# A change to a kernel

A Trainium2 kernel in raw Bass. Each change is traced through the code before it is run; then its result is given, and at the end why.

## The inputs

From the reference program:

~~~python
D_MODEL = 1024
BATCH = 1
SEQ = 256
DEPTH = 2
N_HEADS = 16
HEAD_DIM = D_MODEL // N_HEADS
N_MIXERS = 2
GRID_W = 64
NA_ROWS = 8
NA_COLS = 16
DIL_GROUPS = ((128, 1), (512, 4), (2048, 16))
N_GROUPS = len(DIL_GROUPS)
BAND_BLOCK = 128
D_FF = -(-8 * D_MODEL // (3 * 256)) * 256
RMS_EPS = 1e-6
NEG_INF = -1e30
N_A_LAYERS = (DEPTH + 1) // 2
N_B_LAYERS = DEPTH // 2
DEPTH_2 = 1
CTX_LEN = 256
N_MOD = 6
ADA_SCALE = 0.5
LN_EPS = 1e-5
DN_ALPHA = (2 * DEPTH_2) ** 0.25
DN_BETA = (8 * DEPTH_2) ** -0.25
SSD_HEADS = 8
SSD_HEAD_DIM = 64
SSD_INNER = SSD_HEADS * SSD_HEAD_DIM
SSD_GROUPS = 2
SSD_STATE = 128
SSD_CONV = 3
SSD_CHUNK = 128
SSD_XBC = SSD_INNER + 2 * SSD_GROUPS * SSD_STATE
RWKV_HEADS = 4
RWKV_HEAD_DIM = 64
RWKV_WIDTH = RWKV_HEADS * RWKV_HEAD_DIM
RWKV_DECAY_LORA = 64
RWKV_ICLR_LORA = 64
RWKV_GATE_LORA = 128
RWKV_COLS = 3 * RWKV_WIDTH + 2 * RWKV_DECAY_LORA + 2 * RWKV_ICLR_LORA + RWKV_GATE_LORA
RWKV_LNX_EPS = 64e-5
GLA_HEADS = 4
GLA_KEY_DIM = 32
def setup_inputs(seed=0):
    out = dict(first_inputs(seed))
    for name, value in second_inputs(seed + 1).items():
        if name != "x":
            out[name + "_2"] = value
    return out
def setup_inputs(seed=0):
    import zlib
    import numpy as np
    out = dict(_drawn_inputs(seed))
    spreads = {}
    factors = {'ctx_2': 16.051,
     'c_ctx_2': 5.481,
     'ada_b_2': 2.754,
     'ssd_conv_b_2': 56.67,
     'ssd_dt_bias_2': 37.24,
     'ssd_a_log_2': 30.752,
     'ssd_d_2': 170.854,
     'ssd_norm_w_2': 45.488,
     'rwkv_mu_2': 3.347,
     'rwkv_w0_2': 11.426,
     'rwkv_w2_2': 58.982,
     'rwkv_a0_2': 8.0,
     'rwkv_a2_2': 7.732,
     'rwkv_kk_2': 200.0,
     'rwkv_ka_2': 6.956,
     'rwkv_rk_2': 5.953,
     'rwkv_lnx_w_2': 200.0,
     'rwkv_lnx_b_2': 200.0,
     'gla_gu_2': 17.46,
     'gla_gb_2': 24.003,
     'gla_norm_w_2': 200.0,
     'ln2_b_2': 2.804}
    for name, (base, spread) in spreads.items():
        noise = np.random.default_rng([zlib.crc32(name.encode()), seed]).standard_normal(out[name].shape)
        drawn = base * np.exp(spread * noise) if base else spread * noise
        out[name] = jnp.asarray(drawn.astype(out[name].dtype))
    for name, factor in factors.items():
        out[name] = (out[name] * factor).astype(out[name].dtype)
    return out
~~~

## The kernel

This version passes the check below. Parts that the changes do not touch are left out, as marked.

~~~python
from contextlib import ExitStack
import numpy as np
import concourse.bass as bass
from concourse import mybir
F32 = mybir.dt.float32
F32R = mybir.dt.float32r
I32 = mybir.dt.int32
BF16 = mybir.dt.bfloat16
ALU = mybir.AluOpType
ACT = mybir.ActivationFunctionType
X = mybir.AxisListType.X
P = 128
# ... lines 13 to 16 left out
NT = SEQ // P
# ... lines 18 to 20 left out
HD = 64
# ... lines 22 to 98 left out
SECOND_USE = {
# ... lines 100 to 106 left out
    "spare_rows": ("gl_sums", 2), "mx_up": ("gl_lev", 14), "mx_hid": ("gl_q_n", 14), "mx_silu": ("gl_k_n", 14),
# ... lines 108 to 114 left out
def constants():
# ... lines 116 to 169 left out
    for d in range(2):
        own = [fm[9 * d + 2], fm[9 * d + 1], p == i] + fm[9 * d + 3:9 * d + 9]
        blocks += [m.reshape(P, 2, HD)[np.arange(P), np.arange(P) // HD] for m in own]
    blocks = np.concatenate([m.astype(np.float32) for m in blocks], 1)
    fm = np.concatenate([fm[0], fm[9]], 1).astype(np.float32)
    own = np.arange(SEQ) % 64
    tok = 4 * own + np.arange(SEQ) // 64
# ... lines 177 to 193 left out
def program(nc, d, out, names):
    ctx = ExitStack()
    sems = {}
    def S(name):
        name = SECOND_USE.get(name, (name, 0))[0]
        if name not in sems:
            sems[name] = ctx.enter_context(nc.semaphore(name))
        return sems[name]
    def at(name, n):
        return S(name), SECOND_USE.get(name, (name, 0))[1] + n
# ... lines 204 to 808 left out
    def dil_pe(pe):
# ... lines 810 to 833 left out
        def scores(q):
# ... lines 835 to 843 left out
            for k in range(2):
                for y in range(2):
                    for x in range(2):
                        r, o = slice(HD * x, HD * x + HD), (x + y) % 2
                        own = slice(t * P + HD * o, t * P + HD * o + HD)
                        g = 1 + (k + o) % 2
                        ins = pe.matmul(psum[HD * o:HD * o + HD, 2 * (q % 2) + x, SEQ + HD * k:SEQ + HD * k + HD],
                                        qt[r, g, hp, own], kt[r, g, hp, own], start=True, stop=True)
# ... lines 852 to 1943 left out
    spare = aT.rearrange("p a b -> p (a b)")
    rk_mask = spare[:, 0:1152].rearrange("p (d n i) -> p d n i", d=2, n=9)
    ur = [spare[:, 1152 + 256 * q:1408 + 256 * q] for q in range(2)]
    st = [spare[:, 1664 + 128 * q:1792 + 128 * q].rearrange("p (a i) -> p a i", a=2) for q in range(2)]
    faded = [hid.rearrange("p a b -> p (a b)")[:, 128 * q:128 * q + 128].rearrange("p (a i) -> p a i", a=2) for q in range(2)]
    bon = spare[:, 1920:1928].rearrange("p (t h) -> p t h", t=NT)
# ... lines 1950 to 2419 left out
    def y_lo_pair(k):
        return y_lo[k // 2][:, 2 * (k % 2):2 * (k % 2) + 2, :]
    def out_turn_pe(pe, k, b):
        if k == 2:
            pe.wait_ge(S("o_T"), 2)
        for j, c in enumerate(OUT_PAIRS[k]):
            for t in range(NT):
                ins = pe.transpose(bank(b, P, j * SEQ + t * P), xn[:, t, c * P:(c + 1) * P], ident)
        ins.then_inc(S("o_turned"), 1)
    def out_w_act(act, i, h):
        n, at_h = W_OUT + i, slice(1024 * h, 1024 * h + 1024)
        act.wait_ge(S(f"slot_loaded{n % SLOTS}"), 16 * (n // SLOTS + 1))
        act.activation(out_hi[i][:, 0, at_h], ring[:, n % SLOTS, at_h], ACT.Copy).then_inc(S("w_hi"), 1)
    def out_turned_act(act, k, b):
        c = OUT_PAIRS[k][0]
        act.wait_ge(S("o_turned"), k + 1)
        act.activation(y_hi[:, c:c + 2, :], bank(b).rearrange("p (c s) -> p c s", c=2), ACT.Copy).then_inc(S("o_T"), 1)
        if k == 2:
            act.wait_ge(S("x_split"), X_NO["wo2"] + 1)
        if k < 3:
            act.activation(y_plain[k % 2], bank(b), ACT.Copy).then_inc(S("o_T"), 1)
    def out_early_act(act):
        for h in range(2):
            out_w_act(act, 0, h)
        act.wait_ge(S("rk_T"), 4 * LEVELS)
        beside = iter([(i, h) for i in range(1, 4) for h in range(2)])
        for k in range(7):
            fade_act(act, k)
            if k < 3:
                out_turned_act(act, k, 3 + k % 2)
            for i, h in (next(beside, (4, 0)) for _ in range(1 if k < 3 else 2)):
                if i < 4:
                    out_w_act(act, i, h)
    def out_early_pool(pool):
        def lo(i):
            n = W_OUT + i
            pool.wait_ge(S("w_hi"), W_BASE + 2 * i + 2)
            pool.tensor_tensor(out_lo[i][:, 0, :], ring[:, n % SLOTS, :], out_hi_f[i][:, 0, :], ALU.subtract
                               ).then_inc(S("w_split"), 1)
        lo(0)
        for k in range(3):
            c = OUT_PAIRS[k][0]
            pool.wait_ge(S("o_T"), 2 * k + 2)
            pool.tensor_tensor(y_lo_pair(k), y_plain[k % 2].rearrange("p (c s) -> p c s", c=2), y_hi_f[:, c:c + 2, :],
                               ALU.subtract).then_inc(S("x_split"), 1)
        for i in range(1, 4):
            lo(i)
    def wo_part(pe, i, t, pairs, first, last):
        w = [a[:, 0, :].rearrange("p (c w) -> p c w", c=KC) for a in (out_hi[i], out_lo[i])]
        o, tok = banks(4 + 2 * t, 2)[:, 256 * i:256 * i + 256], slice(t * P, (t + 1) * P)
        for k in pairs:
            for m, c in enumerate(OUT_PAIRS[k]):
                ins = split_product(pe, o, (y_hi[:, c, tok], y_lo_pair(k)[:, m, tok]), [a[:, c, :] for a in w],
                                    first and i % 2 == 0 and (k, m) == (0, 0), last and m == 1, skip_group_check=True)
        return ins
    def wo_pe(pe):
        pe.wait_ge(S("rk_bonus"), 3)
        pe.wait_ge(S("x_split"), X_NO["wo2"] + 3)
        for i in range(4):
            pe.wait_ge(S("w_split"), W_BASE + i + 1)
            wo_part(pe, i, 0, (0, 1, 2), True, False)
        pe.wait_ge(S("rk_kr"), 3)
        out_turn_pe(pe, 3, 1)
        wo_part(pe, 0, 1, (0, 1, 2), True, False)
        pe.wait_ge(S("x_split"), X_NO["wo2"] + 4)
        for i in range(4):
            ins = wo_part(pe, i, 0, (3,), False, True)
        ins.then_inc(S("rows_first"), 1)
        for i in range(1, 4):
            wo_part(pe, i, 1, (0, 1, 2), True, False)
        for i in range(4):
            wo_part(pe, i, 1, (3,), False, True).then_inc(S("item_used"), 1)
    def wo_act(act):
        out_turned_act(act, 3, 1)
        ln_load(act, 0)
        act.dma_start(router_w, d["router_w_2"][0].rearrange("(p c) e -> p c e", p=P)).then_inc(S("router_in"), 16)
    def wo_dve(dve):
        c = OUT_PAIRS[3][0]
        dve.wait_ge(S("o_T"), 7)
        dve.tensor_tensor(y_lo_pair(3), bank(1).rearrange("p (c s) -> p c s", c=2), y_hi_f[:, c:c + 2, :],
# ... lines 2500 to 2508 stand in the diff
    xr_lo_f, xr_lo = both("xr_lo", top[0] + NT * D, NT * KC, P)
    top[0] += 2 * NT * D
    xg = alloc(2, KC, 2 * P)
    ln_w = [xg.rearrange("p a b c -> p (a b c)")[:, 0:D], aT.rearrange("p a b -> p (a b)")[:, 0:D]]
    ln_b = [xg.rearrange("p a b c -> p (a b c)")[:, D:2 * D], aT.rearrange("p a b -> p (a b)")[:, D:2 * D]]
    one_hot_at = top[0]
    one_hot_f, one_hot = zip(*(both(f"one_hot{q}", one_hot_at + q * 512, NT, 2 * P) for q in range(2)))
    slot_is = [mem[:, one_hot_at + 256 * q:one_hot_at + 256 * (q + 1)].bitcast(BF16).rearrange(
        "p (x t j) -> p x t j", x=2, t=NT) for q in range(2)]
    top[0] = one_hot_at + 1024
    rows_at = [top[0], hid_at, rwkv_bottom, rwkv_bottom + D]
    x_in_rows = [[mem[:, a:a + D] for a in rows_at[2 * q:2 * q + 2]] for q in range(2)]
    top[0] += D
    x_rows = nc.dram_tensor("x_rows", (SEQ, D), F32).ap()
    set_at = (ring_at, MEM - 6 * SLOT)
    assert top[0] <= set_at[1]
    w_up = [[mem[:, a + 2 * SLOT * x:a + 2 * SLOT * (x + 1)].rearrange("p (a c n) -> p a c n", a=2, c=KC)
             for x in range(2)] for a in set_at]
    w_down = [[mem[:, a + SLOT * (4 + x):a + SLOT * (5 + x)].rearrange("p (c n) -> p c n", c=2) for x in range(2)]
              for a in set_at]
    w_rows = [[mem[:, a + SLOT * q:a + SLOT * (q + 1)] for q in range(6)] for a in set_at]
    y = xn
    y_rows = nc.dram_tensor("y_rows", ((EXPERTS + SPARES) * OWN, D), F32).ap()
    taken_at = ([rwkv_bottom + n * D for n in range(4)]
                + [rwkv_bottom + 2 * NT * D + n * D for n in range(2)] + [base_top + 128 + n * D for n in range(2)]
                + [set_at[0] + n * D for n in range(8)])
    taken = [mem[:, a:a + D] for a in taken_at]
    def round_of(r, t):
        return [(7 - 2 * r - m, taken[4 * r + 2 * t + m]) for m in range(2)]
    def taken_done(r, t):
        return f"y_taken{(5 * t, 1, 2, 3 + t)[r]}"
    sil = gain_b[:, 0:256]
    hid_tok = gain_b[:, 256:512]
    hid_T = gain_b[:, 512:768].rearrange("p (c j) -> p c j", c=2)
    top[0] = base_top + (27312 - 25080)
    router_w = vrow[:, 0:KC * EXPERTS].rearrange("p (c e) -> p c e", c=KC)
    scores = alloc(NT, EXPERTS)
    sel = alloc(NT, EXPERTS)
    picked = alloc(NT, EXPERTS)
    g8 = alloc(NT, EGROUPS, 8)
    gr = alloc(NT, 64)
    g_eq = alloc(NT, 64)
    gate = alloc(NT, EXPERTS)
    place = alloc(NT, EXPERTS)
    gateT = alloc(SEQ)
    placeT = alloc(SEQ)
    spare_place = alloc(NT, SPARES)
    spare_gate = alloc(NT, SPARES)
    spare_of = alloc(SPARES)
    spare_less = alloc(SPARES)
    spare_row = alloc(SPARES, dt=I32)
    slot_at = alloc(2 * BATCHES, dt=I32)
    slot_to = alloc(2 * BATCHES, dt=I32)
    slot_none = alloc(2)
    PLAIN = 4
    FILLS = (SPARES + EXPERTS) * OWN // 256
    tok_code = alloc(NT // 2, dt=BF16)
    gs = alloc(NT, EGROUPS)
    g_in = alloc(NT, EGROUPS)
    g_out = alloc(NT, EGROUPS)
    t8 = alloc(NT, 8)
    w_sum = alloc(NT)
    spare_n = alloc(4)
    first_row = gr[:, 1, :]
    out_row = sel
    row8 = alloc(NT, TOP_K)
    row8_at = alloc(NT, TOP_K, dt=I32)
    gate8 = alloc(NT, TOP_K)
    hit = gr[:, 0, :]
    own_row = g_eq[:, 0, :]
    assert top[0] <= base_top + (29360 - 25080), top[0]
    def ln_load(act, k):
        for dst, n in ((ln_w[k], f"ln{k + 1}_w_2"), (ln_b[k], f"ln{k + 1}_b_2")):
            act.dma_start(dst, d[n].to_broadcast([P, D])).then_inc(S("ln_rows"), 16)
    def out_ln_act(act):
        root_table(act)
        for t in range(NT):
            act.wait_ge(S("row_var"), 1 + t)
            act.activation(stat[:, 1, t:t + 1], stat[:, 0, 2 * t + 1:2 * t + 2], ACT.Sqrt, bias=ln_eps
                           ).then_inc(S("row_root"), 1)
# ... lines 2589 to 2672 left out
    def router_dve(dve):
# ... lines 2674 to 2680 left out
        for t in range(NT):
            other, own = bc(gs[:, t, :], 1, 8), bc(gs[:, t, :], 2, 8)
            r3, e3 = (a[:, t, :].rearrange("p (g o) -> p g o", g=8) for a in (gr, g_eq))
            link(dve, "dve", dve.tensor_tensor(r3, other, own, ALU.is_gt))
            link(dve, "dve", dve.tensor_tensor(e3, other, own, ALU.is_equal))
# ... lines 2686 to 2815 left out
        for t in range(NT):
            link(dve, "dve", dve.max(row8[:, t, :], out_row[:, t, :]))
            link(dve, "dve", dve.tensor_tensor(hit, picked[:, t, :], C("rank1"), ALU.mult))
            link(dve, "dve", dve.max(t8[:, t, :], hit))
        link(dve, "dve", dve.scalar_tensor_tensor(t8, t8, float(-KEY), row8, ALU.mult, ALU.add))
        dve.tensor_scalar(row8_at, t8, -1.0, None, ALU.add).then_inc(S("row8_at"), 1)
    def gate_dve(dve, n):
        for t in range(NT):
            link(dve, "dve", dve.scalar_tensor_tensor(hit, out_row[:, t, :], row8[:, t, n:n + 1], gate[:, t, :],
                                                      ALU.is_equal, ALU.mult))
            link(dve, "dve", dve.tensor_reduce(gate8[:, t, n:n + 1], hit, X, ALU.add))
    def pair_cols(k, own, spare):
        kind, n = PAIRS[k]
        return (own if kind == "own" else spare)[:, :, 2 * n:2 * n + 2]
    def expert(w, e):
        return w[0, e].rearrange("(p c) n -> p (c n)", p=P)
    def moe_sp(sp):
        sp.wait_ge(*at("item_used", MOE))
        for q, n in ((0, "sh_w1_2"), (1, "sh_w3_2")):
            sp.dma_start(w_rows[1][q], d[n][0].rearrange("(p c) n -> p (c n)", p=P)).then_inc(S("sh_up_in"), 16)
        sp.dma_start(w_rows[1][4], d["sh_w2_2"][0].rearrange("(p c) n -> p (c n)", p=P)).then_inc(S("sh_down_in"), 16)
        def up_rows(k, n, xs):
            for x in xs:
                for m, w in enumerate(("exp_w1_2", "exp_w3_2")):
                    sp.dma_start(w_rows[k % 2][2 * x + m], expert(d[w], 2 * n + x)).then_inc(S(f"up_in{k % 2}"), 16)
        def down_rows(k, n, xs):
            for x in xs:
                sp.dma_start(w_rows[k % 2][4 + x], expert(d["exp_w2_2"], 2 * n + x)).then_inc(S(f"down_in{k % 2}"), 16)
        for k, (kind, n) in enumerate(PAIRS + [("end", 0)]):
            if k == 1:
                up_rows(k, n, [1])
                down_rows(k, n, [1])
                sp.wait_ge(*at("sh_up", 2))
                up_rows(k, n, [0])
                sp.wait_ge(*at("sh_down", 1))
                down_rows(k, n, [0])
                continue
            if kind == "own":
                if k >= 2:
                    sp.wait_ge(*at("mx_up", k - 1))
                up_rows(k, n, range(2))
            if k == 0:
                down_rows(k, n, range(2))
            elif k >= 3 and PAIRS[k - 1][0] == "own":
                sp.wait_ge(*at("mx_y", k - 2))
                down_rows(k - 1, PAIRS[k - 1][1], range(2))
    def moe_pool(pool):
        def fetch(dst, w, s, done):
            rows = d[w][0].rearrange("e (p c) n -> (e p) (c n)", p=P)
            pool.indirect_dma_start(dst, None, rows, bass.IndirectOffsetOnAxis(ap=spare_row[:, s:s + 1], axis=0),
                                    bounds_check=EXPERTS * P - 1, oob_is_err=False).then_inc(S(done), 16)
        def fetch_up(k, n):
            pool.wait_ge(*at("mx_up", k - 1))
            for x in range(2):
                for m, w in enumerate(("exp_w1_2", "exp_w3_2")):
                    fetch(w_rows[k % 2][2 * x + m], w, 2 * n + x, "spare_up_in")
        def fetch_down(k, n):
            pool.wait_ge(*at("mx_y", k - 1))
            for x in range(2):
                fetch(w_rows[k % 2][4 + x], "exp_w2_2", 2 * n + x, "spare_down_in")
        def rows(b):
            pool.wait_ge(*at("slot_at", b - 1))
            if b > 2:
                pool.wait_ge(*at("x_gathered", 4 * (b - 1)))
            for x in range(2):
                pool.indirect_dma_start(x_in_rows[b % 2][x], None, x_rows, bass.IndirectOffsetOnAxis(
                    ap=slot_at[:, 2 * b + x:2 * b + x + 1], axis=0), bounds_check=SEQ - 1, oob_is_err=False
                    ).then_inc(S(f"x_rows{b % 2}"), 16)
        pool.wait_ge(*at("sh_down", 1))
        for x in range(2):
            ins = pool.memset(x_in_rows[0][x], 0.0)
        link(pool, "pool", ins)
        pool.wait_ge(*at("x_saved", 16))
        pool.wait_ge(*at("spare_rows", 3))
        for k, (kind, n) in enumerate(PAIRS):
            if kind == "spare":
                fetch_up(k, n)
            if k > 2 and PAIRS[k - 1][0] == "spare":
                fetch_down(k - 1, PAIRS[k - 1][1])
            if k and k % 2 == 0 and k // 2 + 1 < BATCHES:
# ... lines 2896 to 2902 stand in the diff
                                bounds_check=(SPARES + EXPERTS) * OWN - 1, oob_is_err=False
                                ).then_inc(S(f"y_put{k % 2}"), 16)
    def after(eng, name, n):
        if n > 0:
            eng.wait_ge(*at(name, n))
    def gather_pe(pe, b, u):
        q = b % 2
        if u == 0 and b < 2:
            pe.wait_ge(*at("one_hot", 2 * b + 2))
        elif u == 0:
            pe.wait_ge(*at(f"x_rows{q}", 32 * (b // 2)))
        n = 4 * b + u
        if n >= 2:
            pe.wait_ge(*at("xg", 2 * (n - 1)))
        if b >= 2:
            for i in range(2):
                for x in range(2):
                    ins = pe.transpose(bank((3, 2)[u % 2], P, 256 * i + P * x),
                                       x_in_rows[q][x].rearrange("p (i c) -> p c i", c=KC)[:, 2 * u + i, :], ident)
            ins.then_inc(S("x_gathered"), 1)
            return
        for i in range(2):
            for t in range(NT):
                for m, rows in enumerate((xr_hi, xr_lo)):
                    ins = pe.matmul(bank((3, 2)[u % 2], 256, 256 * i), rows[:, t * KC + 2 * u + i, :], one_hot[q][:, t, :],
                                    start=t == 0 and m == 0, stop=t == 1 and m == 1)
        ins.then_inc(S("x_gathered"), 1)
    def slot_toks_pe(pe, b):
        pe.wait_ge(*at("one_hot", 2 * b + 2))
        if b > 2:
            pe.wait_ge(*at("slot_at", b - 2))
        for x in range(2):
            for t in range(NT):
                ins = pe.matmul(bank(7, 1, x), slot_is[b % 2][:, x, t, :], tok_code[:, t:t + 1], start=t == 0, stop=t == 1)
        ins.then_inc(S("slot_toks"), 1)
    def slot_at_dve(dve, b):
        dve.wait_ge(*at("slot_toks", b - 1))
        link(dve, "dve", dve.tensor_scalar(slot_none, bank(7, 2), 0.5, 8192.0, ALU.is_lt, ALU.mult))
        for x in range(2):
            kind, n = PAIRS[2 * b + x]
            row = (SPARES // 2 + n if kind == "own" else n) * P
            dve.tensor_scalar(slot_to[:, 2 * b + x:2 * b + x + 1], slot_none[:, x:x + 1], C("tok_code")[:, 0:1],
                              float(row + SEQ), ALU.subtract, ALU.add)
        dve.tensor_scalar(slot_at[:, 2 * b:2 * b + 2], bank(7, 2), -1.0, float(SEQ), ALU.mult, ALU.add
                          ).then_inc(S("slot_at"), 1)
    def loaded(k, name, n):
        if PAIRS[k][0] == "spare":
            return at("spare_" + name, n * (PAIRS[k][1] + 1))
        return at(f"{name}{k % 2}", n * sum(kind == "own" for kind, _ in PAIRS[k % 2:k + 1:2]))
    def moe_pe(pe):
        pe.wait_ge(*at("xr_lo", 1))
        gather_pe(pe, 0, 0)
        spare_end_pe(pe)
        gather_pe(pe, 0, 1)
        gather_pe(pe, 0, 2)
        turn_places_pe(pe)
        gather_pe(pe, 0, 3)
        spares_pe(pe)
        def down(k):
            s = k % 2
            pe.wait_ge(*at("hid_T", k + 1))
            pe.wait_ge(*loaded(k, "down_in", 32))
            after(pe, "y1", k)
            for h in range(2):
                for f in range(2):
                    for e in range(2):
                        r = slice(64 * e, 64 * e + 64)
                        ins = pe.matmul(psum[r, 4 + h, :], hid_T[:, f, r], w_down[s][e][:, f, 512 * h:512 * h + 512],
                                        start=f == 0, stop=f == 1)
            ins.then_inc(S("mx_y"), 1)
        for k in range(len(PAIRS)):
            b, x = divmod(k, 2)
            s = k % 2
            up = (0, 6)[k % 2]
            if k and x == 0 and b + 2 < BATCHES:
                slot_toks_pe(pe, b + 2)
            pe.wait_ge(*loaded(k, "up_in", 64))
            pe.wait_ge(*at("xg", KC * (b + 1)))
            after(pe, "mx_hid", k - 1)
            for c in range(KC):
# ... lines 2983 to 2987 left out
            ins.then_inc(S("mx_up"), 1)
            if b + 1 < BATCHES:
                for u in range(2):
                    gather_pe(pe, b + 1, 2 * x + u)
            if k:
                down(k - 1)
            pe.wait_ge(*at("mx_hid", k + 1))
            if k == 0:
                pe.wait_ge(*at("spare_rows", 3))
            for f in range(2):
                ins = pe.transpose(bank(1, P, f * P), hid_tok[:, f::2], ident)
            ins.then_inc(S("hid_turned"), 1)
            if k == 0:
                slot_toks_pe(pe, 2)
        down(len(PAIRS) - 1)
    def xg_act(act, b, u):
        act.wait_ge(*at("x_gathered", 4 * b + u + 1))
        after(act, "mx_up", 2 * b - 2)
        for i in range(2):
            c = 2 * u + i
            act.activation(xg[:, b % 2, c, :], bank((3, 2)[u % 2], 256, 256 * i), ACT.Identity,
                           scale=modT[:, 4, 0, c:c + 1], bias=modT[:, 3, 0, c:c + 1]).then_inc(S("xg"), 1)
    def y_out(act, k):
        kind, n = PAIRS[k]
        row = (SPARES // 2 + n if kind == "own" else n) * P
        act.wait_ge(*at("y1", k + 1))
        act.dma_start(y_rows[row:row + P, :], y[:, k % 2, :]).then_inc(S(f"y_out{k % 2}"), 16)
    def moe_act(act):
        for u in range(4):
            xg_act(act, 0, u)
        for k in range(len(PAIRS)):
            b, x = divmod(k, 2)
            act.wait_ge(*at("mx_up", k + 1))
            after(act, "mx_hid", k)
            act.activation(sil, bank((0, 6)[k % 2], 256), ACT.Silu).then_inc(S("mx_silu"), 1)
            if b + 1 < BATCHES:
                for u in range(2):
                    xg_act(act, b + 1, 2 * x + u)
            if k == 1:
                act.wait_ge(*at("y_filled", 16 * FILLS))
            if 0 < k <= PLAIN:
                y_out(act, k - 1)
    def one_hot_dve(dve, k):
        b, x = divmod(k, 2)
        if b < 2:
            o = one_hot[b][:, :, x * P:(x + 1) * P].rearrange("p t (e j) -> p t e j", e=2)
        else:
            dve.wait_ge(*at("x_gathered", 4))
            o = slot_is[b % 2][:, x].rearrange("p t (e j) -> p t e j", e=2)
        dve.tensor_tensor(o, bc(bc(C("rank1"), 1, 2), 1, NT), bc(pair_cols(k, place, spare_place), 3, 64), ALU.is_equal
                          ).then_inc(S("one_hot"), 1)
    def y_dve(dve, k):
        dve.wait_ge(*at("mx_y", k + 1))
        if k >= PLAIN + 2:
            dve.wait_ge(S(f"y_put{k % 2}"), 16 * ((k - PLAIN) // 2))
        elif k >= 2:
            dve.wait_ge(*at(f"y_out{k % 2}", 16 * (k // 2)))
        elif k == 0:
            dve.wait_ge(*at("x_saved", 16))
        dve.tensor_tensor(y[:, k % 2, :], banks(4, 2), g2_b, ALU.mult).then_inc(S("y1"), 1)
    def moe_dve(dve):
        dve.tensor_copy(tok_code, C("tok_code"))
        for k in range(2, 6):
            one_hot_dve(dve, k)
        for k in range(len(PAIRS)):
            b, x = divmod(k, 2)
            dve.wait_ge(*at("mx_silu", k + 1))
            after(dve, "hid_turned", k)
            dve.tensor_tensor(hid_tok, sil, bank((0, 6)[k % 2], 256, 256), ALU.mult).then_inc(S("mx_hid"), 1)
            if k:
                y_dve(dve, k - 1)
            dve.wait_ge(*at("hid_turned", k + 1))
            after(dve, "mx_y", k)
            dve.tensor_copy(hid_T, bank(1, 256).rearrange("p (c j) -> p c j", c=2)).then_inc(S("hid_T"), 1)
            if k == 0:
                slot_at_dve(dve, 2)
            elif x and b + 3 < BATCHES:
                slot_at_dve(dve, b + 3)
            if x == 0 and b + 3 < BATCHES:
                for n in range(2):
                    one_hot_dve(dve, 2 * b + 6 + n)
            if k == 1:
# ... lines 3070 to 3077 stand in the diff
            add_taken(dve, 3, t)
            for h in range(2):
                link(dve, "dve", dve.bn_stats(stat[:, 2, 12 * t + 6 * h:12 * t + 6 * h + 6],
                                              x_tok[:, t, 512 * h:512 * h + 512]))
            dve.bn_aggr(stat[:, 0, 2 * t:2 * t + 2], stat[:, 2, 12 * t:12 * t + 12]).then_inc(S("row_var"), 1)
# ... lines 3083 to 3101 stand in the diff
                for n, dst in round_of(r, t):
                    pool.indirect_dma_start(dst, None, y_rows[0:rows, :],
                                            bass.IndirectOffsetOnAxis(ap=row8_at[:, t, n:n + 1], axis=0),
                                            bounds_check=rows - 1, oob_is_err=False
                                            ).then_inc(S(taken_done(r, t)), 16)
    def add_taken(dve, r, t):
        if t == 0 or r in (0, 3):
            dve.wait_ge(*at(taken_done(r, t), 16 * (2 if r in (0, 3) else 4)))
        for n, y_t in round_of(r, t):
            link(dve, "dve", dve.scalar_tensor_tensor(x_tok[:, t, :], y_t, gate8[:, t, n:n + 1], x_tok[:, t, :], ALU.mult,
                                                      ALU.add))
    def block2_sp(sp):
        mix_in_sp(sp)
        for e in range(FILLS):
            sp.dma_start(y_rows[256 * e:256 * e + 256, :], d["exp_w1_2"][0, e].rearrange("(r a) n -> r (a n)", a=4)
                         ).then_inc(S("y_filled"), 16)
        for i in range(4):
            load(sp, d["w_out_2"][0].rearrange("(c p) n -> p c n", p=P)[:, :, 256 * i:256 * i + 256], KC, 256)
        moe_sp(sp)
    def block2_pe(pe):
        ctx_turn_pe(pe)
        rms_turn_pe(pe, 0)
        pe.wait_ge(S("norm_T"), KC * 6)
        mixed_pe(pe)
        ssd_pe(pe)
        rwkv_prep_pe(pe)
        rwkv_a_pe(pe)
        rwkv_levels_pe(pe)
        rwkv_scan_pe(pe)
        wo_pe(pe)
        rms_turn_pe(pe, ROUTER_BANK)
        router_pe(pe)
        shared_pe(pe)
        rank_pe(pe)
        shared_down_pe(pe)
        moe_pe(pe)
    def block2_act(act):
        ctx_out_act(act)
        x_root_act(act)
        norm_n["act"] += 1
        for c in range(0, KC, 2):
            x_out(act, c)
        mixed_act(act)
        ssd_act(act)
        rwkv_prep_act(act)
        rwkv_a_act(act)
        rwkv_levels_act(act)
        out_early_act(act)
        rwkv_end_act(act)
        wo_act(act)
        out_ln_act(act)
        rows_hi_act(act)
        router_act(act)
        shared_act(act)
        act.wait_ge(*at("sh_hid", 1))
        ln_load(act, 1)
        moe_act(act)
        last_ln_act(act)
    def block2_dve(dve):
        x_rows_dve(dve)
        for c in range(1, KC, 2):
            x_out(dve, c)
        mixed_dve(dve)
        ssd_dve(dve)
        rwkv_prep_dve(dve)
        rwkv_a_dve(dve)
        rwkv_levels_dve(dve)
        rwkv_scan_dve(dve)
        rwkv_end_dve(dve)
        wo_dve(dve)
        out_ln_dve(dve, g1_b)
        rows_lo_dve(dve)
        router_dve(dve)
        shared_dve(dve)
        rank_dve(dve)
        moe_dve(dve)
        last_ln_dve(dve)
    def block2_pool(pool):
        mixed_pool(pool)
        rwkv_prep_pool(pool)
# ... lines 3182 to 3228 left out
    at = (RPB_C * (5 - half) + NA_COLS - 1 - c)[:, None, None, None] + RPB_R * RPB_C * np.arange(HEADS)[:, None, None]
    at = at + RPB_C * np.arange(6)[:, None] + np.arange(GRID_W)
# ... lines 3231 to 3260 left out
~~~

## The check

Each version is built for the chip and then run in the instruction-level simulator with its race detector on. The run must end, and the outputs must be finite and agree with the reference within bounds. A version can fail by a data race, a semaphore race, a deadlock, NaN or inf, wrong values, a read of memory that it has not written, or a refusal by the build. The simulator fills memory that was never written with NaN and refuses most reads of bytes that still belong to an earlier tile. The race detector takes semaphore waits and drains, with what follows from them, as order. Queue order serves between TensorE's matmuls and transposes, except in the row-tile case below; on another engine it does not order a compute instruction's write after an earlier compute instruction's read, whatever the distance. It also counts as data races, when nothing orders them, two engines on one PSUM bank and 32-partition quadrant, reads included; two matmuls from different row tiles of one tiling mode into one bank and quadrant; and two Pool instructions in which different Q7 cores both read or both write the same 16 partitions, the cores being counted from each operand's start partition. A wait on an engine's compute instruction covers its earlier compute instructions. Most reads of SBUF or PSUM bytes last written under another tensor's name are refused, padding included.

## Change 1, to the kernel above

~~~diff
--- before.py
+++ after.py
@@ -2500,9 +2500,11 @@
                           ALU.subtract).then_inc(S("x_split"), 1)
     MOE = W_OUT + 4
     PAIRS = []
-    for n in range(14):
+    for n in range(13):
         PAIRS += [("own", 2 * n), ("own", 2 * n + 1), ("spare", n)]
-    PAIRS += [("own", 28), ("spare", 14), ("own", 29), ("spare", 15), ("own", 30), ("own", 31)]
+    for n in range(3):
+        PAIRS += [("own", 26 + n), ("spare", 13 + n)]
+    PAIRS += [("own", 29), ("own", 30), ("own", 31)]
     BATCHES = len(PAIRS) // 2
     top[0] = rwkv_bottom
     xr_hi_f, xr_hi = both("xr_hi", top[0], NT * KC, P)
@@ -2896,7 +2898,6 @@
                 rows(k // 2 + 1)
             if k - 3 >= PLAIN:
                 y_put(pool, k - 3)
-        y_put(pool, len(PAIRS) - 3)
     def y_put(pool, k):
         pool.wait_ge(*at("y1", k + 1))
         pool.indirect_dma_start(y_rows, bass.IndirectOffsetOnAxis(ap=slot_to[:, k:k + 1], axis=0), y[:, k % 2, :], None,
@@ -3070,8 +3071,10 @@
                 picks_dve(dve)
             elif 2 <= k < 2 + TOP_K:
                 gate_dve(dve, k - 2)
+        for t in range(NT):
+            add_taken(dve, 0, t)
         y_dve(dve, len(PAIRS) - 1)
-        for r in range(3):
+        for r in range(1, 3):
             for t in range(NT):
                 add_taken(dve, r, t)
         for t in range(NT):
@@ -3083,19 +3086,21 @@
     def take_pool(pool):
         pool.wait_ge(*at("row8_at", 1))
         pool.wait_ge(*at("x_gathered", 4 * BATCHES))
-        pool.wait_ge(*at("mx_up", 46))
         for r in range(4):
             if r == 0:
                 for q in range(2):
                     pool.wait_ge(*at(f"y_out{q}", 16 * 2))
-                    pool.wait_ge(S(f"y_put{q}"), 16 * 21)
+                    pool.wait_ge(S(f"y_put{q}"), 16 * (21 - q))
             elif r == 1:
+                y_put(pool, len(PAIRS) - 3)
+                pool.wait_ge(S("y_put1"), 16 * 21)
+                pool.wait_ge(*at("mx_up", 46))
+            elif r == 2:
                 y_put(pool, len(PAIRS) - 2)
-            elif r == 2:
-                y_put(pool, len(PAIRS) - 1)
                 pool.wait_ge(S("y_put0"), 16 * 22)
                 pool.wait_ge(*at("mx_y", 47))
             elif r == 3:
+                y_put(pool, len(PAIRS) - 1)
                 pool.wait_ge(S("y_put1"), 16 * 22)
             rows = (SPARES + EXPERTS - (4, 4, 2, 0)[r]) * OWN
             for t in range(NT):
~~~

### Trace

1. The hunks, in diff order.
 - PAIRS: 13 triples, then three (own, spare) couples, then own 29, 30, 31. This fixes each pair's index, weight set and batch.
 - `moe_pool`: `y_put(pool, len(PAIRS) - 3)` after the loop is removed.
 - `moe_dve`: `add_taken(dve, 0, t)` moves before `y_dve(47)`, and the later loop starts at r=1.
 - `take_pool`: `mx_up` 46 moves from before r=0 to r=1. The r=0 waits become 16*21 on `y_put0` and 16*20 on `y_put1`. Puts 45, 46, 47 now go to r=1, 2, 3, with a new `y_put1` wait of 16*21 at r=1. The line `rows = (SPARES + EXPERTS - (4, 4, 2, 0)[r]) * OWN` is unchanged.

2. Pair count. 13*3 + 6 + 3 = 48, so BATCHES is still 24. Own indices run 0..25, 26..28, 29..31; spares run 0..12, 13..15. The tail is 39 own26, 40 spare13, 41 own27, 42 spare14, 43 own28, 44 spare15, 45 own29, 46 own30, 47 own31. The old tail had 42 own28, 43 spare14, 44 own29, 45 spare15, 46 own30, 47 own31. Every pair appears once, and pairs 0..38 are unchanged.

3. Can the weight loads hang or mix counts at the new tail? `fetch_up(42)` waits `mx_up` 41, after PE has passed its own wait for spare13 at pair 40. `fetch_up(44)` waits 43. `fetch_down(40)`, `(42)` and `(44)` wait `mx_y` 39, 41, 43, each the last reader of that set's down slots. On SP, `up_rows(45)` waits `mx_up` 44, `up_rows(46)` 45, `up_rows(47)` 46. `down_rows` for 45, 46, 47 waits `mx_y` 44, 45, 46, the last from the ("end", 0) entry. `loaded` takes its counts from PAIRS, so they follow the list. Pool at k=44 issues `rows(23)` after `slot_at` 22 and `x_gathered` 88 (batches 0..21), and PE needs those rows only after `mx_up` 45. No cycle shows.

4. Put counts. The loop issues `y_put(k - 3)` for k=7..47, which is puts 4..44: 21 even (4..44) and 20 odd (5..43). At r=0 the waits 16*21 and 16*(21-1) are exactly met. Put 45 brings odd to 21, 46 brings even to 22, 47 brings odd to 22. All waits match.

5. Does the new DVE order hang? `y_dve(46)` in loop trip 47 waits `y_put0` 16*21, whose puts all come from the Pool loop. `add_taken(0)` then waits for the r=0 gathers, which need puts to 44 (`y1` 45), `x_gathered` 96, `row8_at` and `y_out`. `y_dve(47)` waits `y_put1` 16*((47-4)//2) = 16*21, which put 45 supplies at r=1; put 45 needs `y1` 46, raised by `y_dve(45)` in trip 46. Put 46 needs `y1` 47, before `add_taken(0)`. Put 47 needs `y1` 48 and sits at r=3, after everything `y_dve(47)` needs. The chain advances.

6. Does moving `mx_up` 46 uncover a destination? Round 0 fills `taken[0..3]`, `rwkv_bottom` to +4D: the `xr` halves and `x_in_rows[1]`. PE's gathers read them, the last being batch 23, and `x_gathered` 4*24 covers it. `taken[4]` and `taken[5]` start at `rwkv_bottom` + 4D, which is `xg[:, 0]`; its last user is batch 22, pairs 44 and 45, so `mx_up` 46 is right and now stands before the r=1 gathers. Round 2 into set 0 still follows `mx_y` 47. `y[:, 1]` is rewritten by `y_dve(47)` only after put 45 is complete.

7. Are the right rows in `y_rows` at each round? Round 0 takes n=7 and 6 of a descending `dve.max`. Entry 6 has six larger rows. If those belong to six distinct experts 58..63, entry 6 is at most expert 57, which is own28, put 43. Round 1's entry 4 reaches at most 59 (own29, put 45, waited). Round 2's entry 2 reaches at most 61 (own30, put 46, waited). Round 3 has everything. The values should come out right, as far as the printed lines show how `out_row` is made.

8. Does the source range of each gather keep clear of the put in flight? A gather names `y_rows[0:rows, :]`. Own n stands at `(SPARES // 2 + n) * P`, so two experts make one own pair, and minus 4 drops own30 and own31 only.
 - Old code: at r=0 puts to 45 were complete and the next put was 46 (own30), outside minus 4. At r=1 put 46 was in flight, outside minus 4. At r=2 put 47 (own31) was in flight, outside minus 2. Every range fitted its puts exactly.
 - New code: the r=0 range of minus 4 includes own29. Pool issues the four r=0 gathers and then `y_put(pool, len(PAIRS) - 3)`, which is put 45 and writes own29's rows.
 - r=1 against put 46 and r=2 against put 47 still fit.

9. Is put 45 ordered after the r=0 gathers by anything? Its wait is `y1` 46, from `y_dve(45)` in trip 46, before `add_taken(0)` waits for the gathers. Pool waits on no `y_taken` semaphore. Both are DMAs from one queue, and the Trainium skill's DMA page says that two DMAs through the same engine are not ordered, the completion semaphore being the only order. So range and write overlap with nothing between them.

10. Does an indirect read count as its named range or as the rows fetched? By step 7 no r=0 index lands in own29. Two printed facts point to the range. The slices exist although the indices alone would bound each round. The `y_filled` loads also fill all of `y_rows` first, although empty slots are never fetched, which serves a reader charged with its whole slice. Puts must count by rows written, since otherwise the old put 46 would already meet the r=0 range. The printed text does not settle this fully.

11. Weighing. Counts, deadlock, buffers and values close. The one open place is the r=0 gathers reading `y_rows[0:rows, :]`, own29 included, against put 45, unordered on every schedule. If the read is charged by its slice, the forecast is a DRAM data race; if by fetched rows, the version passes. The exact fit of the old ranges favours the race.

Verdict before the run: it fails with a data race (chance of passing: 36 in 100).

### Result

The version passed the check.

## Why change 1 passed

A near version failed with a semaphore race:

~~~text
SemaphoreRace: PE (I-10805) waits for semaphore $221 spare_up_in >= 960, which can be met by Pool (I-16825) (incremented it to 912), Pool (I-16828) (incremented it to 928), Pool (I-16831) (incremented it to 944), Pool (I-16834) (incremented it to 960) and also by Pool (I-16842) (incremented it to 976), Pool (I-16845) (incremented it to 992), Pool (I-16848) (incremented it to 1008), Pool (I-16851) (incremented it to 1024): on hardware the wait may pass after either.
~~~

From that version to this one:

~~~diff
--- before.py
+++ after.py
@@ -2501,7 +2501,9 @@
     MOE = W_OUT + 4
     PAIRS = []
-    for n in range(14):
+    for n in range(13):
         PAIRS += [("own", 2 * n), ("own", 2 * n + 1), ("spare", n)]
-    PAIRS += [("own", 28), ("spare", 14), ("spare", 15), ("own", 29), ("own", 30), ("own", 31)]
+    for n in range(3):
+        PAIRS += [("own", 26 + n), ("spare", 13 + n)]
+    PAIRS += [("own", 29), ("own", 30), ("own", 31)]
     BATCHES = len(PAIRS) // 2
     top[0] = rwkv_bottom
~~~

The riskiest place is the shared count `spare_up_in`. `fetch_up(k, n)` waits only for `mx_up` k - 1, so PE is sure to be past the waits of pairs 0 to k - 2. `loaded` asks `64 * (n + 1)` for spare n. The previous spare must therefore stand at k - 2 or earlier. With `PAIRS += [("own", 26 + n), ("spare", 13 + n)]` the last spares stand at 38, 40, 42 and 44, and `fetch_up(44)` waits `mx_up` 43, raised by pair 42, after its wait for 960.

In the near version pair 43 was spare14 and pair 44 spare15. `mx_up` 43 then came from own28, before PE's wait for 960. Pool could issue spare15's four fetches, the message's 976 to 1024, beside spare14's 912 to 960. The rule is the message's: two sets of increments may meet one wait. The DMA page agrees, since later completions can fill an earlier count. `spare_down_in` has the same spacing: `fetch_down(44)` waits `mx_y` 43, past the wait of pair 42.

The put counts also hold: 21 even and 20 odd before round 0, then 45, 46 and 47 before rounds 1, 2 and 3.

On a chip. No chip run of this version is shown, and a pass in the simulator leaves that open.

The trace in hindsight. Steps 10 and 11 went wrong. Step 8 is right that the round 0 slice `y_rows[0:rows, :]` takes in own29, whose rows put 45 writes. Step 9 is right that no printed wait orders the two. Step 10 then inferred that the checker counts the whole slice, though it also held that the puts count by rows written; that asymmetry was assumed from the exact fit of the old slices and from `y_filled`.

Step 7 already had the deciding fact. Round 0 takes entries 7 and 6 of a descending `dve.max`, so given its eight distinct experts no index exceeds expert 57, in own28, and put 45 writes only own29's rows. If `out_row`, whose making is not printed, ranks its rows by expert, the bytes touched are disjoint. That the checker counts rows touched is likely from the pass; no message says so.

Step 3 was right and closed the near version's fault for the up loads: "after PE has passed its own wait for spare13 at pair 40". It tested this as a hang and a count mix, without naming the rule that two spares must not be neighbours.

To carry over. When a list that drives shared load semaphores is reordered, check for each load that its guard lies past the consumer's wait for the previous load on that semaphore, or past that load's completion. For an indirect gather beside an unordered put, work out which rows the indices can reach before calling the named slice a race.
